# A change to a kernel

A Trainium2 kernel in raw Bass. Each change is traced through the code before it is run; then its result is given, and at the end why.

## The inputs

From the reference program:

~~~python
D_MODEL = 1024
BATCH = 1
SEQ = 512
DEPTH = 1
GDN_HEADS = 8
GDN_DK = 128
GDN_DV = 128
GDN_CONV = 4
CHUNK = 64
SC_WIDTH = D_MODEL
SC_CONV = 3
D_FF_RAW = (8 * D_MODEL + 2) // 3
D_FF = (D_FF_RAW + 255) // 256 * 256
EPS = 1e-6
N_MOD = 6
QK_W = GDN_HEADS * GDN_DK
V_W = GDN_HEADS * GDN_DV
QKV_W = 2 * QK_W + V_W
Q_OFF = 0
K_OFF = Q_OFF + QK_W
V_OFF = K_OFF + QK_W
Z_OFF = V_OFF + V_W
A_OFF = Z_OFF + V_W
BETA_OFF = A_OFF + GDN_HEADS
SCB_OFF = BETA_OFF + GDN_HEADS
SCC_OFF = SCB_OFF + SC_WIDTH
SCX_OFF = SCC_OFF + SC_WIDTH
GA_OFF = SCX_OFF + SC_WIDTH
GB_OFF = GA_OFF + D_MODEL
IN_COLS = GB_OFF + D_MODEL
DEPTH_2 = 2
N_MIXERS = 4
NORM_EPS = 1e-6
ROPE_THETA = 10000.0
HEAD_DIM = 64
NEG_INF = -1e30
POOL_WINDOWS = (2, 4, 8, 16)
POOL_GROUP = D_MODEL // len(POOL_WINDOWS)
DIFF_HEADS = D_MODEL // (2 * HEAD_DIM)
DIFF_SUBLN_EPS = 1e-5
Q_BLOCK = 128
LRU_WIDTH = D_MODEL
LRU_BLOCKS = D_MODEL // HEAD_DIM
LRU_BLOCK_DIM = LRU_WIDTH // LRU_BLOCKS
LRU_CONV = 4
def setup_inputs(seed=0):
    out = dict(first_inputs(seed))
    for name, value in second_inputs(seed + 1).items():
        if name != "x":
            out[name + "_2"] = value
    return out
def setup_inputs(seed=0):
    import zlib
    import numpy as np
    out = dict(_drawn_inputs(seed))
    spreads = {}
    factors = {'norm1_w': 6.455,
     'gdn_norm_w': 64.0,
     'norm2_w': 64.0,
     'diff_lam_q1_2': 4.619,
     'diff_lam_k1_2': 3.298,
     'diff_lam_k2_2': 2.911,
     'ffn_conv_b_2': 4.737,
     'gdn_a_log': 3.138}
    for name, (base, spread) in spreads.items():
        noise = np.random.default_rng([zlib.crc32(name.encode()), seed]).standard_normal(out[name].shape)
        drawn = base * np.exp(spread * noise) if base else spread * noise
        out[name] = jnp.asarray(drawn.astype(out[name].dtype))
    for name, factor in factors.items():
        out[name] = (out[name] * factor).astype(out[name].dtype)
    return out
~~~

## The kernel

This version passes the check below. Parts that the changes do not touch are left out, as marked.

~~~python
from contextlib import ExitStack
import numpy as np
import concourse.bass as bass
from concourse import mybir
F32, F32R, I32 = mybir.dt.float32, mybir.dt.float32r, mybir.dt.int32
ALU = mybir.AluOpType
ACT = mybir.ActivationFunctionType
AX_X = mybir.AxisListType.X
MULT, ADD, SUB = ALU.mult, ALU.add, ALU.subtract
P = 128
T = 512
D = 1024
KD = D // P
NC = T // P
H = 8
FF = 2816
KF = FF // P
UPS = KF // 2
RING = 4
WINDOWS = (2, 4, 8, 16)
# ... lines 21 to 23 left out
EPS = 1e-6
# ... lines 25 to 32 left out
V_BADA, V_BADAF, V_N1, V_N2, V_NF, V_C, V_MIX, V_PSC, V_FIN = 0, 48, 64, 72, 80, 88, 96, 112, 120
V_CONV, V_SCONV, V_GNW, V_SUB = 128, 224, 248, 249
V_FCW = (256, 384)
# ... lines 36 to 42 left out
S_HALF, S_GNW, S_PI2, S_SUB, S_LAM = 0, 1, 2, 3, 4
S_DT = 5
S_MS, S_RSTD, S_KSQ, S_KSS, S_KN = 8, 12, 16, 20, 24
S_EG, S_ELAST, S_ELEFT, S_LEFT, S_OMS, S_ON = 28, 32, 36, 40, 44, 48
S_KB, S_KBEG, S_KDEC, S_G = 52, 56, 60, 64
S_POOL, S_SHSQ, S_SQX = 68, 72, 73
S_OSQ, S_QSQ, S_ADA = 80, 84, 88
S_MAX, S_NEG, S_SUM, S_REC, S_L = 16, 20, 24, 28, 32
W_GAIN, W_CROSS, W_SHIFT, W_SQ = 3, 4, 5, 6
def constants():
# ... lines 53 to 70 left out
    for n in range(NC):
        for g, w in enumerate(WINDOWS):
            first, last = np.maximum(t - w // 2, 0), np.minimum(t + w // 2, T)
            share = (s + P * n >= first) & (s + P * n < last)
            full = share / (last - first).astype(np.float32) - (s + P * n == t)
            lo, hi = band_span(n, g)
            bands[:, n, g, 0:hi - lo] = full[:, lo:hi]
    return tile, masks, bands
def band_span(n, g):
    half = WINDOWS[g] // 2
# ... lines 81 to 84 left out
        self.slot, self.raw = n0 % RING, n0 % 2
        self.before = n0 + step * i
        self.loads = n0 // 2 + (step // 2) * i
    def ahead(self):
        return Tile(self.n0 + RING, self.step, self.i)
class Stage:
    def __init__(self, tile0, tiles, base, banks, times):
        self.tile0, self.tiles, self.base, self.banks, self.times = tile0, tiles, base, banks, times
    def tile(self, t, i):
        return Tile(self.tile0 + t, self.tiles, i) if self.times > 1 else Tile(self.tile0 + t)
    def out(self, j, i):
        b = self.banks[j]
        loop = self.banks.count(b) * i if self.times > 1 else 0
        return b, self.base[b] + self.banks[:j].count(b) + loop
    def after_first(self):
        base = [n + self.banks.count(b) for b, n in enumerate(self.base)]
# ... lines 101 to 104 left out
    def stage(self, tiles, banks, times=1):
        s = Stage(self.tiles, tiles, tuple(self.outs), tuple(banks), times)
        self.tiles += tiles * times
        for b in range(8):
            self.outs[b] += s.banks.count(b) * times
        return s
# ... lines 111 to 130 left out
HEAD_FILL.update(y0=2, v_new0=2, o_turn=4)
# ... lines 132 to 157 left out
def block_kernel(nc, a, out):
    x_kept = nc.dram_tensor("x_kept", (P, KD, T), F32, kind="Internal").ap()
    stream = Stream()
# ... lines 161 to 163 left out
    LAST = stream.stage(12, [0, 1] * 6)
    GATE = stream.stage(8, [0, 1] * 4, 2)
    WO = stream.stage(4, [5, 6, 0, 1], 2)
    UP = [stream.stage(4, [0, 1, 5, 6], UPS)]
    DOWN = [stream.stage(12, [0, 1] * 2, 2)]
    POOLW = stream.stage(2, [5, 6, 0, 1] * 2)
    UP.append(stream.stage(4, [5, 6, 0, 1], UPS))
    DOWN.append(stream.stage(12, [0, 1] * 2, 2))
    ATT_Q = stream.stage(3, [5, 6, 1])
    ATT_0 = stream.stage(3, [0, 1, 0])
    ATT_H = [stream.stage(3, [0, 1, 0] if _h % 2 else [1, 0, 1]) for _h in range(H - 2)]
# ... lines 175 to 185 stand in the diff
    def split_base(r):
# ... lines 187 to 192 stand in the diff
    ctx = ExitStack()
    with ctx:
        place = [(nc.sbuf_base + 511) // 512 * 512]
        def sb(name, shape, dt=F32, at=None):
            size = int(np.prod(shape[1:])) * 4
            off = place[0] if at is None else at
            if at is None:
                place[0] += size
            assert off + size <= nc.sbuf_usable_end, (name, off + size, nc.sbuf_usable_end)
            return nc.alloc_sbuf_tensor_at(name, list(shape), dt, offset=off)
        raw = sb("raw", [P, 2, KD, P])
        w_hi = sb("w_hi", [P, RING, KD, P], F32R)
        w_lo = sb("w_lo", [P, RING, KD, P], F32R)
        x = sb("x", [P, KD, T])
        h_hi_at = place[0]
# ... lines 208 to 214 left out
        vec = sb("vec", [P, 4 * P])
# ... lines 216 to 219 left out
        small = sb("small", [P, 96])
# ... lines 221 to 228 left out
        tmp = sb("tmp", [P, 6, T])
        wide = place[0]
        end = nc.sbuf_usable_end // 512 * 512
        ident, ones = cst[:, C_ID:C_ID + P], cst[:, C_ONE:C_ONE + P]
# ... lines 233 to 257 left out
        act_hi = sb("act_hi", [P, KF, T], F32R, at=wide)
        act_lo = sb("act_lo", [P, KF, T], F32R, at=wide + 2048 * KF)
# ... lines 260 to 264 left out
        at = {n: sb("at_" + n, [P, T], at=wide + 2048 * j) for j, n in enumerate(names)}
        at.update({n: sb("at_" + n, [P, T], at=wide + 4096 * KF + 2048 * j) for j, n in enumerate(("cos", "sin"))})
# ... lines 267 to 269 left out
        at.update({n: sb("at_" + n, [P, T], F32R, at=wide + 2048 * (6 + j)) for j, n in enumerate(split_names)})
        prob = sb("prob", [P, 2, 2, T], at=wide + 2048 * 12)
        a_sb = sb("a_sb", [P, 2, T], at=wide + 2048 * 16)
        at_hi = sb("a_t_hi", [P, NC, T], F32R, at=wide + 2048 * 18)
        at_lo = sb("a_t_lo", [P, NC, T], F32R, at=wide + 2048 * 22)
        ao_hi = sb("ao_hi", [P, H, T], F32R, at=wide + 2048 * 26)
# ... lines 276 to 281 stand in the diff
        y_half, u_half = [ps[0:64, b, 0:2 * P].rearrange("p (n c) -> p n c", n=NC) for b in (4, 6)]
        x_half = ps[0:64, 5, 0:P].rearrange("p (n c) -> p n c", n=NC)
        def part_z(v, p):
            return v[:, T * p:T * p + T]
        def chunks(v):
            return v.rearrange("p (n c) -> p n c", n=NC)
        def part(v, n):
            return v[:, P * n:P * n + P]
        def halves(v, which):
            return v.rearrange("p (n a two c) -> p n a two c", n=NC, a=2, two=2)[:, :, :, which]
        ones_pairs = ones[:, 0:64].rearrange("p (a c) -> p a c", a=2).unsqueeze(1).to_broadcast([P, NC, 2, 32])
# ... lines 293 to 302 left out
        def col4(c):
            return small[:, c:c + NC]
# ... lines 305 to 308 left out
        def col(buf, c):
            return buf[:, c:c + 1] if isinstance(c, int) else buf[:, bass.ds(c, 1)]
# ... lines 311 to 314 left out
        def sem(name):
            return ctx.enter_context(nc.semaphore(name))
        w_landed = [sem("w_landed0"), sem("w_landed1")]
        hi_ready, lo_ready = sem("hi_ready"), sem("lo_ready")
        tile_done = sem("tile_done")
        out_used = {b: sem(f"out_used{b}") for b in (0, 1, 5, 6, 7)}
        cst_in, pack_in, x_in, ab_in = sem("cst_in"), sem("pack_in"), sem("x_in"), sem("ab_in")
        ada_in = [sem(f"ada_in{k}") for k in range(KD)]
        masks_in, x_sq, ada_row, pro_row = sem("masks_in"), sem("x_sq"), sem("ada_row"), sem("pro_row")
        bands_in, pos_in, lam_in_s, out_done = sem("bands_in"), sem("pos_in"), sem("lam_in_s"), sem("out_done")
        pro_pe, pro_act, pro_dve, pro_pool = sem("pro_pe"), sem("pro_act"), sem("pro_dve"), sem("pro_pool")
        x_even, x_odd = sem("x_even"), sem("x_odd")
        ada0_own, ab_act, ab_dve, ab_pe = sem("ada0_own"), sem("ab_act"), sem("ab_dve"), sem("ab_pe")
        mod_ready = sem("mod_ready")
        sq_own, sq_done = sem("sq_own"), sem("sq_done")
        fsq_act, fsq_add = sem("fsq_act"), sem("fsq_add")
        n_pe, n_dve, n_pool, sq_last = sem("n_pe"), sem("n_dve"), sem("n_pool"), sem("sq_last")
        n_t, n_ht, n_hi, h_ready = sem("n_t"), sem("n_ht"), sem("n_hi"), sem("h_ready")
        g_pe, g_dve, g_act, g_pool = sem("g_pe"), sem("g_dve"), sem("g_act"), sem("g_pool")
        cv_act, cv_dve, sc_dve = sem("cv_act"), sem("cv_dve"), sem("sc_dve")
        ada_land = [sem("ada_land0"), sem("ada_land1")]
        ada_own, ada_all = sem("ada_own"), sem("ada_all")
        sc_split, mixed, mix_hi, mix_lo = sem("sc_split"), sem("mixed"), sem("mix_hi"), sem("mix_lo")
        f_act, f_dve, f_hi, f_lo = sem("f_act"), sem("f_dve"), sem("f_hi"), sem("f_lo")
        pl_hi, pl_lo, pl_sq, pl_own = sem("pl_hi"), sem("pl_lo"), sem("pl_sq"), sem("pl_own")
        pl_cross, pl_scaled, pl_sums, pl_mean = sem("pl_cross"), sem("pl_scaled"), sem("pl_sums"), sem("pl_mean")
        pl_rstd, pl_shift, shift_out, pl_z = sem("pl_rstd"), sem("pl_shift"), sem("shift_out"), sem("pl_z")
# ... lines 342 to 349 stand in the diff
        def by_tile(v):
            return v.rearrange("(r p) -> r p", p=P)
        def by_row_tile(v):
            return v.rearrange("j (r p) -> (j r) p", p=P)
        vectors = ((V_C, by_tile(a["c"][0])), (V_BADA, by_tile(a["b_ada"][0])), (V_BADAF, by_tile(a["b_ada_f"])),
                   (V_N1, by_tile(a["norm1_w"][0])), (V_N2, by_tile(a["norm2_w"][0])), (V_NF, by_tile(a["normf_w"])),
                   (V_MIX, by_row_tile(a["mix_norm_2"])), (V_PSC, by_tile(a["pool_scale_2"][0])),
                   (V_FIN, by_tile(a["final_norm_2"])), (V_CONV, by_row_tile(a["gdn_conv_w"][0])),
# ... lines 358 to 366 left out
        w_dn = [rows(w) for w in (a["w_ffn_out"][0], a["ffn_w_down_2"][0], a["ffn_w_down_2"][1])]
# ... lines 368 to 378 left out
        def _(sp):
# ... lines 380 to 451 left out
            with sp.Fori(0, 2) as i:
# ... lines 453 to 455 left out
            with sp.Fori(0, 2) as i:
                for m in range(4):
                    load(WO.tile(m, i), cols(w_o, i * (4 * P) + m * P))
            def feed_forward(f):
                with sp.Fori(0, UPS) as i:
# ... lines 461 to 466 stand in the diff
                            k = min(KD, KF - KD * c)
                            load(DOWN[f].tile(3 * m + c, i), cols(w_dn[f], i * (4 * P) + m * P, KD * c, k), k)
            feed_forward(0)
            for t in range(2):
                tile = POOLW.tile(t, 0)
                sp.wait_ge(lo_ready, tile.before - 1)
                dst = raw[:, tile.raw].rearrange("p (g k e) c -> p (g k) (e c)", g=2, k=2)
                sp.dma_start(dst, pool_w[:, 2 * t:2 * t + 2].rearrange("p g k c -> p (g k) c"))\
                  .then_inc(w_landed[tile.raw], 16)
            sp.wait_ge(tile_done, DOWN[0].tile(9, 1).before + 1)
            sp.dma_start(bands[:], a["const_bands"]).then_inc(bands_in, 16)
            sp.dma_start(pos_i[0:1, :], a["positions_2"].rearrange("(o t) -> o t", o=1)).then_inc(pos_in, 16)
            for n, name in enumerate(("diff_lam_q1_2", "diff_lam_k1_2", "diff_lam_q2_2", "diff_lam_k2_2")):
                sp.dma_start(lam_in[:, n // 2, n % 2], a[name]).then_inc(lam_in_s, 16)
            feed_forward(1)
            for t, which in enumerate((1, 0, 2)):
                load(ATT_Q.tile(t, 0), cols(w_qkv, which * D))
            for h, stage in enumerate([ATT_0] + ATT_H):
                for t, which in enumerate((1, 0, 2)):
                    load(stage.tile(t, 0), cols(w_qkv, (h + 1) * P + which * D))
            for m in range(KD):
                load(ATT_7.tile(m, 0), cols(rows(w_ao), m * P, 0, H - 1), H - 1)
            tile = ATT_WO.tile(0, 0)
            sp.wait_ge(lo_ready, tile.before - 1)
# ... lines 491 to 496 stand in the diff
                    sp.wait_ge(ready, n + 1)
                    sp.dma_start(out_t[:, n, cs], o_tok[:, n, cs]).then_inc(out_done, 16)
            sp.wait_ge(out_done, 16 * KD)
        @block.gpsimd
        def _(pool):
            minus_half = small[:, S_HALF:S_HALF + 1].to_broadcast([P, NC])
# ... lines 503 to 513 left out
            def factor(r):
                pool.wait_ge(n_dve, r + 1)
                nc.gpsimd.tensor_tensor(col4(S_RSTD), col4(S_MS), minus_half, ALU.pow).then_inc(n_pool, 1)
            def sum_seven(stage):
                for m in range(KD - 1):
                    b, before = stage.out(m % 4, m // 4)
                    pool.wait_ge(out_used[b], before + 1)
                    add_square(m)
            pool.wait_ge(pro_dve, 2)
            nc.gpsimd.memset(small[:, S_HALF:S_HALF + 1], -0.5).then_inc(pro_pool, 1)
# ... lines 524 to 532 left out
            def head(h, splits=None):
# ... lines 534 to 564 left out
                nc.gpsimd.tensor_tensor(col4(S_ON), col4(S_OMS), minus_half, ALU.pow).then_inc(g_pool, 1)
# ... lines 566 to 573 left out
            for half in range(2):
                ms = slice(4 * half, 4 * half + 4)
                pool.wait_ge(mixed, 4 * half + 4)
                nc.gpsimd.dma_start(x[:, ms], x_kept[:, ms]).then_inc(x_back[half], 16)
            pool.wait_ge(mix_lo, KD)
            sum_seven(WO)
            factor(N_FFN)
            sum_seven(DOWN[0])
            factor(N_OUT1)
            pool.wait_ge(pl_mean, 1)
            nc.gpsimd.tensor_tensor(col4(S_POOL), col4(S_MS), minus_half, ALU.pow).then_inc(pl_rstd, 1)
            factor(N_FFN0)
            sum_seven(DOWN[1])
            factor(N_ATT)
            def att_head(h):
                pool.wait_ge(t_dve, step(ATT_DVE, "mean", h))
                nc.gpsimd.tensor_tensor(col4(S_ON), col4(S_OMS), minus_half, ALU.pow).then_inc(t_pool, 1)
# ... lines 591 to 598 stand in the diff
                if isinstance(tile.before, int) and tile.before >= N_TILES:
                    return
                act.wait_ge(w_landed[tile.raw], 16 * tile.loads + 16)
                if tile.n0 >= RING:
                    act.wait_ge(tile_done, tile.before - 3)
                nc.scalar.activation(w_hi[:, tile.slot], raw[:, tile.raw], ACT.Copy).then_inc(hi_ready, 1)
            def next_tile(stage, t, i):
                tile = stage.tile(t, i)
                split(tile.ahead())
                act.wait_ge(tile_done, tile.before + 1)
                return stage.out(t, i)
            def weighted(m):
                b, before = DOWN[0].out(m % 4, m // 4)
                act.wait_ge(out_used[b], before + 1)
                nc.scalar.activation(h_hi[:, m], x[:, m], ACT.Copy, scale=col(wsc[:, W_GAIN], m)).then_inc(pl_hi, 1)
                if m >= 3:
                    act.wait_ge(pl_scaled, m - 2)
                nc.scalar.activation(tmp[:, 2 + m % 2] if m else scaled_sq, x[:, m], ACT.Square,
                                     scale=col(wsc[:, 2], m)).then_inc(pl_sq, 1)
            def shifted(m):
                act.wait_ge(n_t, m + 1)
                nc.scalar.activation(x[:, m], tmp[:, 2 + m % 2], ACT.Identity, bias=col(mod, SHF + m)).then_inc(n_ht, 1)
            def shifted_hi(r, shift):
                for m in range(KD):
                    act.wait_ge(n_ht, scaled_base(r) + m + 1)
                    nc.scalar.activation(h_hi[:, m], tmp[:, 2 + m % 4], ACT.Identity, bias=shift(m)).then_inc(n_hi, 1)
            def unnormed_hi(r, gain, m):
                nc.scalar.activation(h_hi[:, m], x[:, m], ACT.Copy, scale=col(vec, gain + m)).then_inc(n_hi, 1)
            def keep_rows(r):
                act.wait_ge(n_pe, 2 * r + 2)
                nc.scalar.activation(sq_tmp[:], bank(3), ACT.Copy).then_inc(rows_out, 1)
            def square(r, m):
                if m >= 6:
                    act.wait_ge(fsq_add, (KD - 2) * DVE_SUMS.index(r) + 1)
                nc.scalar.activation(tmp[:, m % 6], x[:, m], ACT.Square).then_inc(fsq_act, 1)
            def square_last(stage):
# ... lines 635 to 656 stand in the diff
            act.wait_ge(pro_dve, 2)
            act.dma_start(small[0:H, S_DT:S_DT + 1], a["gdn_dt_bias"][0].rearrange("(p o) -> p o", o=1)).then_inc(ab_in, 16)
            act.dma_start(alog[:], a["gdn_a_log"].to_broadcast([P, H])).then_inc(ab_in, 16)
            act.wait_ge(pro_dve, 3)
            nc.scalar.activation(cact[:, 0], vec[:, V_C:V_C + KD], ACT.Tanh, scale=0.5).then_inc(pro_act, 1)
            split(Tile(0))
            split(Tile(1))
            for m in range(1, KD, 2):
                act.wait_ge(pro_pe, m + 2)
                nc.scalar.activation(x[:, m], bank(m), ACT.Copy).then_inc(x_odd, 1)
            for n in range(NC):
                squares = nc.scalar.activation(o_tok[:, n], x_tok[:, n], ACT.Square,
                                               accum_out=small[:, S_SQX + n:S_SQX + n + 1])
            squares.then_inc(x_sq, 1)
            act.wait_ge(pro_row, 1)
            nc.scalar.activation(ada0_sum[0:1, 0:T], bank(4)[0:1], ACT.Copy).then_inc(ada_row, 1)
# ... lines 673 to 676 left out
            def decay_exp():
# ... lines 678 to 680 left out
                nc.scalar.activation(ab[1][:], ab[1][:], ACT.Exp, scale=-1.0).then_inc(ab_act, 1)
                act.wait_ge(ab_in, 32)
                nc.scalar.activation(alog[:], alog[:], ACT.Exp).then_inc(ab_act, 1)
            def conv_tap(stage, t, i, n, hh):
                b, before = stage.out(t, i)
                act.wait_ge(tile_done, stage.tile(t, i).before + 1)
# ... lines 687 to 720 left out
            def head(stage, i, h, late=None):
                more = stage is HEAD
                def ahead(t):
                    split(stage.tile(t, i).ahead())
# ... lines 725 to 732 left out
                for n in range(NC):
                    k_sq = nc.scalar.activation(part(gd["y_t"], n), part(bank(2), n), ACT.Square,
                                                accum_out=small[:, S_KSQ + n:S_KSQ + n + 1])
# ... lines 736 to 751 left out
                for n in range(NC):
                    q_sq = nc.scalar.activation(part(gd["th"], n), part(bank(5), n), ACT.Square, scale=(P * EPS) ** 0.5,
                                                accum_out=small[:, S_QSQ + n:S_QSQ + n + 1])
# ... lines 755 to 792 left out
                for n in range(NC):
                    after_pe(f"o{n}")
                    nc.scalar.activation(part(gd["dia"], n), part(bank(O_BANK[n]), n), ACT.Square,
                                         accum_out=small[:, S_OSQ + n:S_OSQ + n + 1]).then_inc(g_act, 1)
# ... lines 797 to 832 left out
            def rope_tables():
                act.wait_ge(rp_dve, 8)
                nc.scalar.activation(at["sin"][:], tmp[:, 0], ACT.Sin).then_inc(rp_act, 1)
                nc.scalar.activation(tmp[:, 1], tmp[:, 0], ACT.Abs).then_inc(rp_act, 1)
# ... lines 837 to 839 left out
            def feed_forward(f):
                base = 0 if f == 0 else 2 * UPS + 4 * UPS * (f - 1)
                own = 4 * UPS * (f - 1)
                with act.Fori(0, UPS) as i:
                    for j in range(2):
                        if f == 0:
                            b, before = next_tile(UP[f], 2 * j, i)
                            nc.scalar.activation(tmp[:, j], bank(b), ACT.Tanh, scale=0.5).then_inc(f_act, 1)
                        else:
# ... lines 849 to 851 left out
                            nc.scalar.activation(tmp[:, 2 + j], tmp[:, j], ACT.Identity,
                                                 bias=col(vec, 2 * i + (V_FCB + KF * (f - 1) + j)),
                                                 scale=col(vec, 2 * i + (V_FCW[f - 1] + KF + j))).then_inc(f_act, 1)
                            act.wait_ge(f_dve, 4 * i + (own + 2 * j + 2))
                            nc.scalar.activation(tmp[:, j], tmp[:, 2 + j], ACT.Gelu).then_inc(f_act, 1)
                        split(UP[f].tile(2 * j + 1, i).ahead())
                        b, before = UP[f].out(2 * j + 1, i)
                        if f == 0:
                            act.wait_ge(out_used[b], before + 1)
                        else:
                            act.wait_ge(f_gu, 2 * i + (2 * UPS * (f - 1) + j + 1))
# ... lines 863 to 868 stand in the diff
                        square_last(DOWN[f])
                        if f == 1:
                            unnormed_hi(N_ATT, V_MIX + KD, m)
                    split(DOWN[f].tile(n % 12, n // 12).ahead())
                    if f == 0 and n % 3 == 2:
                        weighted(m)
                    if f == 1 and n % 3 == 2 and m < KD - 1:
# ... lines 876 to 885 stand in the diff
            for p in range(2):
                act.wait_ge(pl_shift, p + 1)
                nc.scalar.activation(part_z(shift_z, p), bank(p), ACT.Copy).then_inc(shift_out, 1)
            for m in range(4):
# ... lines 890 to 892 left out
            for n in (2, 3):
                nc.scalar.activation(bands[:, n], bands[:, n], ACT.Copy, scale=small[:, S_POOL + n:S_POOL + n + 1])\
# ... lines 895 to 909 left out
            def rope_swap(stage, t, n):
                act.wait_ge(tile_done, stage.tile(t, 0).before + 1)
# ... lines 912 to 920 left out
            def att_head(stage, h, nxt):
# ... lines 922 to 924 left out
                def exp(q):
# ... lines 926 to 928 left out
                    for c in range(2):
                        s = 2 * (q % 2) + c
                        e = nc.scalar.activation(prob[:, q % 2, c], bank(2 + s), ACT.Exp, bias=small[:, S_NEG + s:S_NEG + s + 1],
                                                 scale=0.125, accum_out=small[:, S_SUM + s:S_SUM + s + 1])
# ... lines 933 to 969 left out
                act.wait_ge(t_dve, step(ATT_DVE, "scale", h))
                nc.scalar.activation(ao_hi[:, h], at["o_n"][:], ACT.Copy).then_inc(t_act, 1)
                if not nxt:
                    split(Tile(after + 8))
            for t, swap in enumerate(("swap", "o_sq")):
                b, before = ATT_Q.out(t, 0)
                act.wait_ge(tile_done, ATT_Q.tile(t, 0).before + 1)
# ... lines 977 to 982 left out
            nc.scalar.activation(at["k_hi"][:], at["rot"][:], ACT.Copy).then_inc(rp_act, 1)
            split(ATT_Q.tile(0, 0).ahead())
            act.wait_ge(rp_dve, ROPE_SETUP + 4)
            nc.scalar.activation(at["q_hi"][:], at["o_n"][:], ACT.Copy).then_inc(rp_act, 1)
            split(ATT_Q.tile(1, 0).ahead())
            act.sem_inc(t_act, 1)
            for h, stage in enumerate([ATT_0] + ATT_H):
                att_head(stage, h, True)
            att_head(ATT_7, H - 1, False)
            for m in range(KD):
                b, before = ATT_WO.out(m, 0)
                act.wait_ge(out_used[b], before + 1)
                unnormed_hi(N_FFN1, V_FFN + KD, m)
                square(N_FFN1, m)
# ... lines 997 to 1003 stand in the diff
                if isinstance(tile.before, int) and tile.before >= N_TILES:
                    return
                dve.wait_ge(hi_ready, tile.before + 1)
                nc.vector.tensor_tensor(w_lo[:, tile.slot], raw[:, tile.raw], w_hi[:, tile.slot].bitcast(F32), SUB)\
                  .then_inc(lo_ready, 1)
            def next_tile(stage, t, i):
                tile = stage.tile(t, i)
                split(tile.ahead())
                dve.wait_ge(tile_done, tile.before + 1)
                return stage.out(t, i)
            def add_square(r, m):
                base = (KD - 2) * DVE_SUMS.index(r)
                dve.wait_ge(fsq_act, KD * DVE_SUMS.index(r) + m + 1)
                if m > 1:
                    dve.wait_ge(fsq_add, base + m - 1)
                nc.vector.tensor_tensor(sq_sum[:], tmp[:, 0] if m == 1 else sq_sum[:], tmp[:, m % 6], ADD).then_inc(fsq_add, 1)
# ... lines 1020 to 1039 left out
            def mean_squares(r):
                dve.wait_ge(n_pe, 2 * r + 1)
                nc.vector.tensor_scalar(col4(S_MS), bank(2)[:, 0:NC], EPS, None, ADD).then_inc(n_dve, 1)
# ... lines 1043 to 1048 left out
            def normed_shift(r, scale, shift, late=None):
                token_factor(r, late)
                def lo(m):
# ... lines 1052 to 1117 left out
            def conv_taps(stage, t, i, n, hh, taps=(1, 2, 3)):
                b, before = stage.out(t, i)
                buf = conv_bufs[n]
# ... lines 1121 to 1180 left out
                def ahead(t):
                    split(stage.tile(t, i).ahead())
# ... lines 1183 to 1392 left out
            sums = ps[0:32, 4, 0:24 * H].rearrange("p (h j b) -> p h j b", h=H, j=6)
# ... lines 1394 to 1456 left out
            def feed_forward(f):
                base = 0 if f == 0 else 2 * UPS + 4 * UPS * (f - 1)
# ... lines 1459 to 1496 left out
                def down():
                    for n in range(KD):
                        m, i = n % 4, n // 4
                        for c in range(2):
                            split(DOWN[f].tile(3 * m + c, i).ahead())
                        last = DOWN[f].tile(3 * m + 2, i)
                        dve.wait_ge(tile_done, last.before + 1)
                        b, before = DOWN[f].out(m, i)
                        if f == 0:
                            nc.vector.scalar_tensor_tensor(x[:, n], bank(b), col(mod, G2 + n), x[:, n], MULT, ADD)\
                              .then_inc(out_used[b], 1)
                            weighted(n, b, before)
                        else:
                            nc.vector.tensor_tensor(x[:, n], x[:, n], bank(b), ADD).then_inc(out_used[b], 1)
                        if f == 1:
                            dve.wait_ge(out_used[b], before + 1)
                            unnormed_lo(N_ATT, V_MIX + KD, n)
                        if n < KD - 1:
                            split(last.ahead())
                def weighted(m, b, before):
                    dve.wait_ge(out_used[b], before + 1)
                    if m:
                        dve.wait_ge(pl_cross, m)
                        nc.vector.scalar_tensor_tensor(cross, x[:, m], col(wsc[:, W_CROSS], m), cross, MULT, ADD).then_inc(pl_cross, 1)
                    else:
                        nc.vector.tensor_scalar(cross, x[:, m], col(wsc[:, W_CROSS], m), None, MULT).then_inc(pl_cross, 1)
                    if m == KD - 1:
                        mean_squares(N_OUT1)
                    weighted_lo(m)
                def weighted_lo(m):
                    dve.wait_ge(pl_hi, m + 1)
                    nc.vector.scalar_tensor_tensor(h_lo[:, m], x[:, m], col(wsc[:, W_GAIN], m), h_hi[:, m].bitcast(F32), MULT, SUB)\
                      .then_inc(pl_lo, 1)
                    if m:
                        dve.wait_ge(pl_sq, m + 1)
                        if m > 1:
                            dve.wait_ge(pl_scaled, m - 1)
# ... lines 1534 to 1540 stand in the diff
            dve.wait_ge(pos_in, 16)
            nc.vector.tensor_copy(pos_f[32:33], pos_i[0:1]).then_inc(rp_dve, 1)
            def z_out(n, p):
                if n < NC - 1:
                    dve.wait_ge(pl_z, (NC - 1) * p + n + 1)
                else:
                    dve.wait_ge(tile_done, POOLW.tile(p, 0).before + 1)
                dve.wait_ge(shift_out, p + 1)
                nc.vector.scalar_tensor_tensor(part_z(z_tok[:, n], p), bank(Z_BANK[n, p]), small[:, S_RSTD + n:S_RSTD + n + 1],
                                               part_z(shift_z, p), MULT, ADD).then_inc(z_ready, 1)
            def outer(m):
                if m >= 2:
                    dve.wait_ge(n_ht, scaled_base(N_OUT1) + m - 1)
                nc.vector.scalar_tensor_tensor(tmp[:, 2 + m % 2], x[:, m], col(wsc[:, 2], m), bank(3), MULT, MULT).then_inc(n_t, 1)
            dve.wait_ge(n_pe, 2 * N_OUT1 + 2)
            dve.wait_ge(n_pool, N_OUT1 + 1)
# ... lines 1557 to 1571 left out
            nc.vector.tensor_scalar(ms, ms, 0.0, EPS, ALU.max, ADD).then_inc(pl_mean, 1)
# ... lines 1573 to 1639 left out
            def att_head(stage, h, nxt):
# ... lines 1641 to 1705 left out
                dve.wait_ge(t_pe, step(ATT_PE, "sums", h))
                nc.vector.tensor_scalar(col4(S_OMS), bank(7)[:, 0:NC], SUBLN_EPS, None, ADD).then_inc(t_dve, 1)
# ... lines 1708 to 1716 left out
                dve.wait_ge(t_act, step(ATT_ACT, "hi", h))
# ... lines 1718 to 1724 left out
            for h, stage in enumerate([ATT_0] + ATT_H):
                att_head(stage, h, True)
            att_head(ATT_7, H - 1, False)
            def attended_in(m):
                b, before = ATT_WO.out(m, 0)
                if m < KD - 1:
                    dve.wait_ge(wo_out, m + 1)
                else:
                    dve.wait_ge(tile_done, ATT_WO.tile(0, 0).before + 1)
                nc.vector.tensor_tensor(x[:, m], x[:, m], bank(b), ADD).then_inc(out_used[b], 1)
# ... lines 1735 to 1746 stand in the diff
                b, before = out
                if not (isinstance(before, int) and before == 0):
                    pe.wait_ge(out_used[b], before)
                return b
            def term(dst, tile, k, hi, lo, first, last):
                nc.tensor.matmul(dst, w_hi[:, tile.slot, k], hi, start=first, stop=False)
                nc.tensor.matmul(dst, w_hi[:, tile.slot, k], lo, start=False, stop=False)
                return nc.tensor.matmul(dst, w_lo[:, tile.slot, k], hi, start=False, stop=last)
            def quarter(stage, t, j, i, q):
                tile = stage.tile(t, i)
                if q == 0:
                    pe.wait_ge(lo_ready, tile.before + 1)
                    open_out(stage.out(j, i))
                for k in (2 * q, 2 * q + 1):
                    last = term(bank(stage.banks[j]), tile, k, h_hi[:, k], h_lo[:, k], k == 0, k == KD - 1)
                if q == 3:
                    last.then_inc(tile_done, 1)
            def product(stage, t, i, hi, lo):
                tile = stage.tile(t, i)
                pe.wait_ge(lo_ready, tile.before + 1)
                b = open_out(stage.out(t, i))
                for k in range(KD):
                    last = term(bank(b), tile, k, hi[:, k], lo[:, k], k == 0, k == KD - 1)
                last.then_inc(tile_done, 1)
            def turn(dst, src, n_rows=P):
                return nc.tensor.transpose(dst, src, ident[0:n_rows, 0:n_rows])
            def product_group(outs, hi, lo, ready, together=KD, between=None):
                pairs = []
                for stage, t in outs:
                    tile = stage.tile(t, 0)
                    pe.wait_ge(lo_ready, tile.before + 1)
                    pairs.append((tile, open_out(stage.out(t, 0))))
                for k in range(together):
                    pe.wait_ge(ready[0], ready[1] + k + 1)
                    for tile, b in pairs:
                        last = term(bank(b), tile, k, hi[:, k], lo[:, k], k == 0, k == KD - 1)
                        if k == KD - 1:
                            last.then_inc(tile_done, 1)
                for n, (tile, b) in enumerate(pairs):
                    if between is not None and n < 2:
                        between(n)
                    for k in range(together, KD):
                        if n == 0:
                            pe.wait_ge(ready[0], ready[1] + k + 1)
                        last = term(bank(b), tile, k, hi[:, k], lo[:, k], False, k == KD - 1)
# ... lines 1792 to 1797 left out
            def sums(r, between=None):
                if r in POOL_SUMS:
                    pe.wait_ge(sq_done, (KD - 1) * (POOL_SUMS.index(r) + 1))
                else:
                    pe.wait_ge(fsq_add, (KD - 2) * (DVE_SUMS.index(r) + 1))
                for n in range(NC):
                    nc.tensor.matmul(bank(2)[:, n:n + 1], part(sq_sum, n), inv_d_col, start=n == 0, stop=False, skip_group_check=True)
                if between is not None:
                    between(0)
                if r in POOL_SUMS:
                    pe.wait_ge(sq_last, POOL_SUMS.index(r) + 1)
                else:
                    pe.wait_ge(fsq_act, KD * (DVE_SUMS.index(r) + 1))
                last_sq = tmp[:, 5 if r in POOL_SUMS else (KD - 1) % 6]
                for n in range(NC):
                    s = nc.tensor.matmul(bank(2)[:, n:n + 1], part(last_sq, n), inv_d_col, start=False, stop=True, skip_group_check=True)
                s.then_inc(n_pe, 1)
# ... lines 1815 to 1998 left out
            def feed_forward(f, r):
# ... lines 2000 to 2006 left out
                def down(m, i):
                    b = open_out(DOWN[f].out(m, i))
                    for c in range(3):
                        tile = DOWN[f].tile(3 * m + c, i)
                        pe.wait_ge(lo_ready, tile.before + 1)
                        pe.wait_ge(f_lo, KF * f + min(KD * (c + 1), KF))
                        for k in range(min(KD, KF - KD * c)):
                            n = KD * c + k
                            last = term(bank(b), tile, k, act_hi[:, n], act_lo[:, n], n == 0, n == KF - 1)
                        last.then_inc(tile_done, 1)
                if f < 2:
                    with pe.Fori(0, 2) as i:
# ... lines 2019 to 2035 stand in the diff
                tile = POOLW.tile(p, 0)
                pe.wait_ge(lo_ready, tile.before + 1)
                if p:
                    b7, before7 = DOWN[0].out(3, 1)
                    pe.wait_ge(out_used[b7], before7 + 1)
                else:
                    b6, before6 = DOWN[0].out(2, 1)
                    pe.wait_ge(out_used[b6], before6 + 1)
                for g in (0, 1):
                    for k in (0, 1):
# ... lines 2046 to 2048 left out
                        last = z_term(dst, tile, g, k, rows_hi, rows_lo)
                last.then_inc(pl_shift, 1)
# ... lines 2051 to 2056 left out
            def z_piece(n, p):
# ... lines 2058 to 2064 left out
                for g in (0, 1):
                    for k in (0, 1):
                        c = 4 * p + 2 * g + k
                        dst = bank(Z_BANK[n, p])[:, 2 * P * g:2 * P * g + 2 * P]
                        last = z_term(dst, tile, g, k, part(h_hi[:, c], n), part(h_lo[:, c], n))
# ... lines 2070 to 2088 left out
            for m in range(KD):
# ... lines 2090 to 2092 left out
                for n in range(NC):
                    lo, hi = band_span(n, g)
                    last = nc.tensor.matmul(bank(b)[:, lo:hi], part(z_tok[:, n], m), bands[:, n, g, 0:hi - lo],
# ... lines 2096 to 2106 left out
            def last_projection(m):
                tile = ATT_WO.tile(0, 0)
                b = open_out(ATT_WO.out(m, 0))
                last = term(bank(b), tile, m, ao_hi[:, H - 1], ao_lo[:, H - 1], True, True)
                last.then_inc(wo_out if m < KD - 1 else tile_done, 1)
            def projection(m, k):
# ... lines 2113 to 2118 left out
                last = term(bank(ATT_7.banks[m]), tile, k, ao_hi[:, k], ao_lo[:, k], k == 0, k == H - 2)
# ... lines 2120 to 2126 left out
            def att_head(stage, h, nxt):
# ... lines 2128 to 2171 left out
                fill("sums")
# ... lines 2173 to 2175 left out
            for h, stage in enumerate([ATT_0] + ATT_H):
                att_head(stage, h, True)
            att_head(ATT_7, H - 1, False)
            pe.wait_ge(lo_ready, ATT_WO.tile(0, 0).before + 1)
            pe.wait_ge(t_dve, step(ATT_DVE, "lo", H - 1))
# ... lines 2181 to 2188 stand in the diff
    from concourse import mybir as _mybir
    from concourse.bass_utils import run_bass_kernel_spmd as _run
    nc = _bacc.Bacc("TRN2", target_bir_lowering=False, num_devices=1)
    arrays = {name: _np.ascontiguousarray(v) for name, v in inputs.items() if _np.size(v)}
    tile, masks, bands = constants()
    arrays.update(const_tile=tile, const_masks=masks, const_bands=bands)
    aps = {name: nc.dram_tensor(name, v.shape, _mybir.dt.from_np(v.dtype), kind="ExternalInput").ap()
           for name, v in arrays.items()}
    out = nc.dram_tensor("out", (1, T, D), F32, kind="ExternalOutput").ap()
# ... lines 2198 to 2200 left out
~~~

## The check

Each version is built for the chip and then run in the instruction-level simulator with its race detector on. The run must end, and the outputs must be finite and agree with the reference within bounds. A version can fail by a data race, a semaphore race, a deadlock, NaN or inf, wrong values, a read of memory that it has not written, or a refusal by the build. The simulator fills memory that was never written with NaN and refuses most reads of bytes that still belong to an earlier tile.

## Change 1, to the kernel above

~~~diff
--- before.py
+++ after.py
@@ -175,11 +175,11 @@
     ATT_7 = stream.stage(8, [1, 0] * 4)
     ATT_WO = stream.stage(1, [1, 0] * 4)
     UP.append(stream.stage(4, [5, 6, 0, 1], UPS))
-    DOWN.append(stream.stage(12, [0, 1] * 2, 2))
+    TOK_DOWN = stream.stage(KF, [])
     N_TILES = stream.tiles
-    N_MIX, N_FFN, N_OUT1, N_FFN0, N_ATT, N_FFN1, N_OUT2 = range(7)
+    N_MIX, N_FFN, N_OUT1, N_FFN0, N_ATT, N_FFN1 = range(6)
     SPLIT_NORMS = (N_MIX, N_FFN, N_FFN0, N_ATT, N_FFN1)
-    POOL_SUMS = (N_FFN, N_OUT1, N_ATT, N_OUT2)
+    POOL_SUMS = (N_FFN, N_OUT1, N_ATT)
     DVE_SUMS = (N_FFN0, N_FFN1)
     SCALED_NORMS = (N_MIX, N_FFN, N_OUT1)
     LATE_NORMS = (N_FFN0, N_ATT, N_FFN1)
@@ -187,6 +187,8 @@
         return KD * SPLIT_NORMS.index(r)
     def scaled_base(r):
         return KD * SCALED_NORMS.index(r)
+    TOK_BANK = ((2, 3, 4, 7), (5, 6, 0, 1))
+    TOGETHER = 3
     AB_LINKS = 26
     O_BANK = (3, 5, 3, 5)
     Z_BANK = {(0, 0): 4, (1, 0): 7, (2, 0): 5, (3, 0): 6, (0, 1): 0, (1, 1): 1, (2, 1): 4, (3, 1): 7}
@@ -276,6 +278,7 @@
         ao_lo = sb("ao_lo", [P, H, T], F32R, at=wide + 2048 * 34)
         lam_in = masks[0:1, 0:2].rearrange("o c (e d) -> o c e d", e=2)
         o_tok = sb("o_tok", [P, NC, D], at=h_hi_at)
+        fin_gain = sb("fin_gain", [P, D], at=h_hi_at + 16384)
         ps = ctx.enter_context(nc.psum_tensor("ps", [P, 8, T], F32))
         def bank(b):
             return ps[:, b, :]
@@ -342,8 +345,9 @@
         z_ready, bands_ready = sem("z_ready"), sem("bands_ready")
         t_pe, t_dve, t_act, t_pool = sem("t_pe"), sem("t_dve"), sem("t_act"), sem("t_pool")
         rp_pe, rp_act, rp_dve = sem("rp_pe"), sem("rp_act"), sem("rp_dve")
-        fin_pe, fin_act, fin_x = sem("fin_pe"), sem("fin_act"), sem("fin_x")
-        fin_half, fin_dve, rows_out, rope_rows = sem("fin_half"), sem("fin_dve"), sem("rows_out"), sem("rope_rows")
+        fin_pe, fin_sq, fin_gain_in = sem("fin_pe"), sem("fin_sq"), sem("fin_gain_in")
+        fin_own, fin_wide, fin_ms, fin_rstd = sem("fin_own"), sem("fin_wide"), sem("fin_ms"), sem("fin_rstd")
+        fin_dve, fin_act, rows_out, rope_rows = sem("fin_dve"), sem("fin_act"), sem("rows_out"), sem("rope_rows")
         f_gu = sem("f_gu")
         wo_out, pl_out = sem("wo_out"), sem("pl_out")
         x_saved, x_back = sem("x_saved"), [sem("x_back0"), sem("x_back1")]
@@ -461,6 +465,8 @@
                     for j in range(2):
                         load(UP[f].tile(2 * j, i), cols(w_up[f], i * (2 * P) + j * P))
                         load(UP[f].tile(2 * j + 1, i), cols(w_up[f], i * (2 * P) + (FF + j * P)))
+                if f == 2:
+                    return
                 with sp.Fori(0, 2) as i:
                     for m in range(4):
                         for c in range(3):
@@ -491,6 +497,15 @@
             sp.dma_start(raw[:, tile.raw], w_ao[(H - 1) * P:H * P, :].rearrange("p (m c) -> p m c", c=P))\
               .then_inc(w_landed[tile.raw], 16)
             feed_forward(2)
+            for t in range(KF):
+                tile, half, pair = TOK_DOWN.tile(t, 0), t // UPS, t % UPS
+                if t == 7:
+                    sp.wait_ge(tile_done, TOK_DOWN.tile0)
+                    sp.dma_start(fin_gain[:], a["final_norm_2"].rearrange("(o d) -> o d", o=1).to_broadcast([P, D]))\
+                      .then_inc(fin_gain_in, 16)
+                sp.wait_ge(lo_ready, tile.before - 1)
+                sp.dma_start(raw[:, tile.raw].rearrange("p (k e) c -> p k (e c)", k=2),
+                             w_dn[2][:, 2 * pair:2 * pair + 2, T * half:T * half + T]).then_inc(w_landed[tile.raw], 16)
             for n in range(NC):
                 for half, ready in enumerate((fin_dve, fin_act)):
                     cs = slice(T * half, T * half + T)
@@ -591,8 +606,10 @@
             for h in range(H):
                 att_head(h)
             factor(N_FFN1)
-            sum_seven(DOWN[2])
-            factor(N_OUT2)
+            for n in range(NC):
+                pool.wait_ge(fin_ms, n + 1)
+                nc.gpsimd.tensor_tensor(small[:, S_RSTD + n:S_RSTD + n + 1], small[:, S_MS + n:S_MS + n + 1],
+                                        small[:, S_HALF:S_HALF + 1], ALU.pow).then_inc(fin_rstd, 1)
         @block.scalar
         def _(act):
             def split(tile):
@@ -635,22 +652,27 @@
                 b, before = stage.out(3, 1)
                 act.wait_ge(out_used[b], before + 1)
                 nc.scalar.activation(tmp[:, 5], x[:, KD - 1], ACT.Square).then_inc(sq_last, 1)
-            def final_weighted(m):
-                if m >= 4:
-                    act.wait_ge(fin_pe, m - 3)
-                b, before = DOWN[2].out(m % 4, m // 4)
-                act.wait_ge(out_used[b], before + 1)
-                nc.scalar.activation(tmp[:, m % 4], x[:, m], ACT.Copy, scale=col(vec, V_FIN + m)).then_inc(fin_x, 1)
-            def first_half():
-                act.wait_ge(fin_pe, 4)
+            def out_squares(half, n):
+                if half == 0:
+                    act.wait_ge(tile_done, TOK_DOWN.tile(UPS - 1, 0).before + 1)
+                else:
+                    act.wait_ge(fin_pe, n + 1)
+                c = (S_OSQ, S_QSQ)[half] + n
+                nc.scalar.activation(tmp[:, n], bank(TOK_BANK[half][n]), ACT.Square, accum_out=small[:, c:c + 1]).then_inc(fin_sq, 1)
+            def scaled_half(n):
+                act.wait_ge(fin_wide, NC + n + 1)
+                act.wait_ge(fin_rstd, n + 1)
+                nc.scalar.activation(o_tok[:, n, T:2 * T], o_tok[:, n, T:2 * T], ACT.Copy,
+                                     scale=small[:, S_RSTD + n:S_RSTD + n + 1]).then_inc(fin_act, 1)
+            def token_down():
+                for t in range(KF):
+                    split(TOK_DOWN.tile(t, 0).ahead())
+                    if t == UPS:
+                        for n in range(NC):
+                            out_squares(0, n)
                 for n in range(NC):
-                    nc.scalar.activation(o_tok[:, n, 0:T], bank(3 + n), ACT.Copy).then_inc(fin_half, 1)
-            def second_half():
-                act.wait_ge(fin_pe, KD)
-                act.wait_ge(n_pool, N_OUT2 + 1)
-                for n in range(NC):
-                    nc.scalar.activation(o_tok[:, n, T:2 * T], bank(3 + n), ACT.Copy, scale=small[:, S_RSTD + n:S_RSTD + n + 1])\
-                      .then_inc(fin_act, 1)
+                    out_squares(1, n)
+                    scaled_half(n)
             act.dma_start(cst[:], a["const_tile"]).then_inc(cst_in, 16)
             for first, src in vectors[:9]:
                 act.dma_start(pack[first % P:first % P + src.shape[0], first // P, :], src).then_inc(pack_in, 16)
@@ -863,6 +885,9 @@
                         nc.scalar.activation(dyn(act_hi, 2 * i + j), tmp[:, 4 + j], ACT.Copy).then_inc(f_hi, 1)
                 if f == 1:
                     rope_tables()
+                if f == 2:
+                    token_down()
+                    return
                 for n in range(24):
                     m = n // 3
                     if n == 23:
@@ -876,10 +901,6 @@
                         b, before = DOWN[f].out(m % 4, m // 4)
                         act.wait_ge(out_used[b], before + 1)
                         unnormed_hi(N_ATT, V_MIX + KD, m)
-                    if f == 2 and n % 3 == 2:
-                        final_weighted(m)
-                        if m == 4:
-                            first_half()
             act.wait_ge(mod_ready, 5)
             shifted_hi(N_FFN, lambda m: col(mod, SH2 + m))
             feed_forward(0)
@@ -997,7 +1018,6 @@
             split(ATT_WO.tile(0, 0).ahead())
             keep_rows(N_FFN1)
             feed_forward(2)
-            second_half()
         @block.vector
         def _(dve):
             def split(tile):
@@ -1534,7 +1554,32 @@
                         nc.vector.tensor_tensor(scaled_sq, scaled_sq, tmp[:, 2 + m % 2], ADD).then_inc(pl_scaled, 1)
                 if f == 1:
                     rope_tables()
-                down()
+                if f == 2:
+                    token_down()
+                else:
+                    down()
+            def token_down():
+                def wide(half, n):
+                    dve.wait_ge(fin_sq, NC * half + n + 1)
+                    cs = slice(T * half, T * half + T)
+                    nc.vector.tensor_tensor(o_tok[:, n, cs], bank(TOK_BANK[half][n]), fin_gain[:, cs], MULT).then_inc(fin_wide, 1)
+                for t in range(KF):
+                    split(TOK_DOWN.tile(t, 0).ahead())
+                    if t == UPS:
+                        dve.wait_ge(fin_gain_in, 16)
+                        for n in range(NC):
+                            wide(0, n)
+                        nc.vector.tensor_scalar(col4(S_OMS), col4(S_OSQ), 1.0 / D, EPS, MULT, ADD).then_inc(fin_own, 1)
+                for n in range(NC):
+                    dve.wait_ge(fin_sq, NC + n + 1)
+                    dve.wait_ge(fin_own, 1)
+                    nc.vector.scalar_tensor_tensor(small[:, S_MS + n:S_MS + n + 1], small[:, S_QSQ + n:S_QSQ + n + 1], 1.0 / D,
+                                                   small[:, S_OMS + n:S_OMS + n + 1], MULT, ADD).then_inc(fin_ms, 1)
+                    wide(1, n)
+                    dve.wait_ge(fin_wide, n + 1)
+                    dve.wait_ge(fin_rstd, n + 1)
+                    nc.vector.tensor_scalar(o_tok[:, n, 0:T], o_tok[:, n, 0:T], small[:, S_RSTD + n:S_RSTD + n + 1], None, MULT)\
+                      .then_inc(fin_dve, 1)
             normed_shift(N_FFN, lambda m: col(wsc[:, 1], m), lambda m: col(mod, SH2 + m), WO.tile(3, 1).ahead())
             feed_forward(0)
             split(DOWN[0].tile(11, 1).ahead())
@@ -1735,12 +1780,6 @@
             unnormed(N_FFN1, V_FFN + KD, attended_in, (ATT_WO.tile(0, 0).ahead(),))
             dve.wait_ge(rows_out, 3)
             feed_forward(2)
-            mean_squares(N_OUT2)
-            dve.wait_ge(n_pool, N_OUT2 + 1)
-            dve.wait_ge(fin_half, NC)
-            for n in range(NC):
-                nc.vector.tensor_scalar(o_tok[:, n, 0:T], o_tok[:, n, 0:T], small[:, S_RSTD + n:S_RSTD + n + 1], None, MULT)\
-                  .then_inc(fin_dve, 1)
         @block.tensor
         def _(pe):
             def open_out(out):
@@ -2019,17 +2058,42 @@
                         for m in range(4):
                             down(m, i)
                 else:
-                    for n in range(KD):
-                        down(n % 4, n // 4)
-                        if n:
-                            final_turn(n - 1)
-            def final_turn(m):
-                pe.wait_ge(fin_x, m + 1)
-                if m == 4:
-                    pe.wait_ge(fin_half, NC)
-                for n in range(NC):
-                    t = turn(part(bank(3 + n), m % 4), part(tmp[:, m % 4], n))
-                t.then_inc(fin_pe, 1)
+                    token_down()
+            def token_down():
+                def token_terms(half, n, pair):
+                    tile, b = TOK_DOWN.tile(UPS * half + pair, 0), TOK_BANK[half][n]
+                    w = [buf[:, tile.slot].rearrange("p (k e) c -> p k (e c)", k=2) for buf in (w_hi, w_lo)]
+                    for e in range(2):
+                        k = 2 * pair + e
+                        hi, lo = part(act_hi[:, k], n), part(act_lo[:, k], n)
+                        nc.tensor.matmul(bank(b), hi, w[0][:, e], start=False, stop=False, skip_group_check=True)
+                        nc.tensor.matmul(bank(b), lo, w[0][:, e], start=False, stop=False, skip_group_check=True)
+                        last = nc.tensor.matmul(bank(b), hi, w[1][:, e], start=False, stop=k == KF - 1, skip_group_check=True)
+                    return last
+                def ready(half, pair):
+                    pe.wait_ge(lo_ready, TOK_DOWN.tile(UPS * half + pair, 0).before + 1)
+                    pe.wait_ge(f_lo, 2 * KF + 2 * pair + 2)
+                for half in range(2):
+                    for b in TOK_BANK[half]:
+                        if half:
+                            pe.wait_ge(out_used[b], TOK_DOWN.base[b])
+                    for n, b in enumerate(TOK_BANK[half]):
+                        for m in range(4):
+                            nc.tensor.matmul(part(bank(b), m), part(x[:, 4 * half + m], n), ident, start=m == 0, stop=False,
+                                             is_transpose=True, skip_group_check=True)
+                    apart = UPS - TOGETHER if half else UPS
+                    for pair in range(apart):
+                        ready(half, pair)
+                        for n in range(NC):
+                            last = token_terms(half, n, pair)
+                        last.then_inc(tile_done, 1)
+                    if half:
+                        for pair in range(apart, UPS):
+                            ready(half, pair)
+                        for n in range(NC):
+                            for pair in range(apart, UPS):
+                                last = token_terms(half, n, pair)
+                            last.then_inc(fin_pe, 1)
             norm(N_FFN)
             feed_forward(0, N_FFN)
             def shift_products(p):
@@ -2181,8 +2245,6 @@
             for m in range(KD):
                 last_projection(m)
             feed_forward(2, N_FFN1)
-            sums(N_OUT2)
-            final_turn(KD - 1)
 def kernel(**inputs):
     import numpy as _np
     import concourse.bacc as _bacc
~~~

### Trace

1. Hunks in order.
- Stream: DOWN[2] becomes `TOK_DOWN`, KF = 22 tiles, no banks; N_OUT2 goes.
- `TOK_BANK = ((2,3,4,7),(5,6,0,1))`, `TOGETHER = 3`.
- `fin_gain` [P, D] at h_hi_at + 16384.
- New semaphores: fin_sq, fin_gain_in, fin_own, fin_wide, fin_ms, fin_rstd.
- SP: 22 weight loads into `raw`; fin_gain load at t = 7.
- Pool: pow of S_MS columns into S_RSTD.
- ACT: `out_squares`, `scaled_half`, `token_down`; final_weighted and both halves go.
- DVE: `wide`, S_OMS, S_MS, scaling of o_tok[:, n, 0:T].
- PE: transposes of x into the banks, then `token_terms`; `sums(N_OUT2)` and `final_turn` go.

2. Shapes. UPS = 11. Tile t has half t // 11 and pair t % 11. The load moves 2 × 512 values per partition, and a raw slot holds 8 × 128 = 1024. With k = 2, `(e c)` is 4 × 128 = 512. k = 2·pair + e runs 0..21. The matmul takes lhsT act[:, k] token block n [128 ff, 128 tokens] and rhs [128 ff, 512], giving one bank of [tokens, 512]. The transposes put x[:, 4·half + m] block n at columns 128m of the same bank. The layouts agree. Both product operands are F32R.

3. Ring counts. Let t0 = TOK_DOWN.tile0.
- ACT splits tile t0+t+4 after `tile_done >= t0+t+1`. PE raises tile_done for t = 0..10 (half 0) and t = 11..18 (half 1, apart = 8), ending at t0+19.
- The last real split is t = 17 (tile t0+21), which needs t0+18. For t ≥ 18 the N_TILES test returns early.
- Tiles t0+19..21 use three of four slots. PE reads them last and nothing refills them.
- SP's last wait is `lo_ready >= t0+20`, which is reachable.
- t0 could change raw parity only for TOK_DOWN itself, and `loads = n0 // 2` follows n0.
No wait outruns its counter.

4. `f_lo >= 2*KF + 2*pair + 2`: 46 at pair 0, 66 at pair 10. The old form `KF*f + min(...)` also ends at 66, so the base agrees.

5. Written-bits. m = 0 has start=True; m = 1..3 and all products have start=False. The Trainium skill, PSUM — Partial Sum Buffer, states that first_mm clears the bits of the whole bank, that later matmuls overwrite where the bit is clear, and that an fp32 transpose sets its bits. So m = 1..3 overwrite, and the products add onto x. Only narrow transposes are said never to accumulate; x is F32. The residual is correct.

6. Half 1 banks 5, 6, 0, 1. `pe.wait_ge(out_used[b], TOK_DOWN.base[b])` covers every earlier staged output, the UP[2] readers included. x[:, 4..7] was finished before UP[2] and is no longer written. Those four banks are safe.

7. Half 0 banks 2, 3, 4, 7: is there a wait before the transposes? The wait sits under `if half:`, so half 0 has none. `ready(0, 0)` comes only after the 16 transposes. These writes therefore follow the last UP[2] product with only the orders PE gained up to the end of UP[2].
- Bank 2: read by `mean_squares`, then n_dve, Pool factor, n_pool, then PE's row step counted in `n_pe >= 2r+2`. That chain passes through PE before UP[2] ends.
- Banks 4 and 7: the last attention readers precede `pe.wait_ge(t_dve, step(ATT_DVE, "lo", H-1))`.
- Bank 3: `keep_rows(N_FFN1)` on ACT copies `bank(3)` into sq_tmp and raises rows_out. DVE waits `rows_out >= 3` before feed_forward(2). PE reuses UP banks 5, 6, 0, 1 on each of 11 trips with `open_out` waiting on out_used from those DVE consumers. The bank 3 read is thereby ordered before the new write.
The UP[2] consumer lines are left out. With rows kept in sq_tmp, no printed line reads banks 2, 3, 4, 7 during UP[2].

8. Reads of half 0 banks. ACT `out_squares(0, n)` waits `tile_done >= t0+11`, raised by the last matmul of pair 10. The Trainium skill, TensorE: Matmul & The Clock Gate, states matmuls end in program order, so all four banks are complete. DVE `wide(0, n)` waits `fin_sq >= n+1`, after ACT has left that bank. Meanwhile ACT is on bank n+1 and PE is on 5, 6, 0, 1, so no two engines share a bank. In half 1, ACT waits `fin_pe >= n+1` and DVE waits `fin_sq >= 4+n+1`. PE has by then moved to later banks.

9. `tmp[:, n]` as ACT scratch, n = 0..3. UP[2] uses tmp 0..5 on ACT and DVE. The first new write follows tile_done t0+11, which follows `f_lo >= 66`, the end of the UP work. Is tmp[:, n] written twice by ACT without order? Half 1's write waits fin_pe, but PE never waits on fin_sq. Between the two writes ACT splits tiles t0+16..21. `scaled_half(0)` waits fin_wide 5, which follows fin_sq 5, and that covers n ≥ 1. For n = 0 the chain is: DVE `wide(0, 0)` waits fin_sq 1, its later split raises lo_ready for t0+16..21, PE waits on those in `ready`, then fin_pe, then ACT. The second write is ordered after the first.

10. fin_gain and o_tok. o_tok is 4 × 1024 × 4 = 16384 bytes at h_hi_at, the size of h_hi [8, 512]. fin_gain takes the next 4096 bytes. The allocation there is left out; it is at most part of the h buffers. The load waits `tile_done >= t0`, after all UP[2] products that read h_hi and h_lo. DVE waits `fin_gain_in >= 16` before the first read. o_tok writes begin after fin_sq 1, also past t0. Every o_tok column is written by `wide` before it is scaled.

11. Statistics.
- S_OMS reads S_OSQ 80..83 after `wide(0, 3)` waited fin_sq 4. It forms sum/1024 + EPS.
- S_MS[n] waits `fin_sq >= 5+n` and `fin_own >= 1`, then adds S_QSQ/1024.
- Pool waits fin_ms n+1 and raises fin_rstd. All its operands are SBUF.
- Squares are taken before the gain, as the norm needs.
- Does accum_out add onto old column contents? The Trainium skill says only that results add into the engine's accumulator. `head` writes the same columns once per head without any printed clear, which matches a fresh sum per instruction.

12. Tail by hand. For n = 0: fin_pe 1, fin_sq 5, fin_ms 1, fin_wide 5, fin_rstd 1, then DVE scales 0:T (`fin_wide >= 1` covers its own write) and ACT scales T:2T (`fin_wide >= 5`). For n = 3: fin_sq 8, fin_wide 8, fin_rstd 4. ACT issues out_squares(1, n+1) after scaled_half(n), whose waits depend only on fin_sq 5+n. No cycle forms. Each new semaphore has one incrementing engine. SP sends eight stores and waits for 128 = 16·KD.

13. Removed waits. sum_seven(DOWN[2]), square_last for f = 2 and sums(N_OUT2) leave together. POOL_SUMS keeps its first three indices. Two semaphores leave and six arrive, a net gain of four; the visible count is near 110. `wide` has one PSUM input, which is legal.

14. Weighing. No printed line yields a fault. The riskiest new access is the unwaited write of banks 2, 3, 4, 7. It is closed by `dve.wait_ge(rows_out, 3)` and the out_used waits of UP[2]. Next comes accumulation onto transposed x, closed by `start=m == 0` on fp32 data. The forecast is a pass, with residual risk in the omitted UP lines.

Verdict before the run: it passes the check (chance of passing: 70 in 100).

### Result

The version passed the check. It also gave the right result on a Trainium2 chip.

## Why change 1 passed

A near version failed with a data race:

~~~text
PsumBankConflict: PSUM bank conflict (core 0): DVE READ(ps) and the earlier Activation READ(ps) both use PSUM bank 2, partitions 0-31, and nothing orders them: the earlier instruction is Activation instruction #1129 and engine DVE is only synchronized with Activation instructions through #1128.
Prior Instruction I-3098 : ACT Activation wait:S[tile_done]>=323 out=[dt.float32@tmp_72_set:[[3072, 128], [1, 512]], dt.float32@small_64_set+80:[[96, 128], [1, 1]]] in=[dt.float32@ps_set+1024:[[4096, 128], [1, 512]], 0, 1, 0] func=ActivationFunctionType.Square  update:S[fin_sq]++1
[cut]
~~~

From that version to this one:

~~~diff
--- before.py
+++ after.py
@@ -1561,8 +1561,5 @@
             def token_down():
                 def wide(half, n):
-                    if half == 0:
-                        dve.wait_ge(tile_done, TOK_DOWN.tile(UPS - 1, 0).before + 1)
-                    else:
-                        dve.wait_ge(fin_pe, n + 1)
+                    dve.wait_ge(fin_sq, NC * half + n + 1)
                     cs = slice(T * half, T * half + T)
                     nc.vector.tensor_tensor(o_tok[:, n, cs], bank(TOK_BANK[half][n]), fin_gain[:, cs], MULT).then_inc(fin_wide, 1)
@@ -1573,12 +1570,11 @@
                         for n in range(NC):
                             wide(0, n)
-                        dve.wait_ge(fin_sq, NC)
                         nc.vector.tensor_scalar(col4(S_OMS), col4(S_OSQ), 1.0 / D, EPS, MULT, ADD).then_inc(fin_own, 1)
                 for n in range(NC):
-                    wide(1, n)
                     dve.wait_ge(fin_sq, NC + n + 1)
                     dve.wait_ge(fin_own, 1)
                     nc.vector.scalar_tensor_tensor(small[:, S_MS + n:S_MS + n + 1], small[:, S_QSQ + n:S_QSQ + n + 1], 1.0 / D,
                                                    small[:, S_OMS + n:S_OMS + n + 1], MULT, ADD).then_inc(fin_ms, 1)
+                    wide(1, n)
                     dve.wait_ge(fin_wide, n + 1)
                     dve.wait_ge(fin_rstd, n + 1)
~~~

The weakest place was the evacuation of the `TOK_BANK` banks, which two engines read: ACT in `out_squares` and DVE in `wide`. The Trainium skill, PSUM — Partial Sum Buffer, states that two engines on one bank and quadrant collide, reads against reads included.

`dve.wait_ge(fin_sq, NC * half + n + 1)` keeps them apart. ACT raises `fin_sq` on the Square that reads `bank(TOK_BANK[half][n])`, values 1..4 for half 0 and 5..8 for half 1, so DVE reads a bank only after ACT has left it.

In the near version `wide` waited on `tile_done` for half 0 and on `fin_pe` for half 1, the same waits as ACT. Both engines were ordered after PE but not against each other. The message names bank 2, which is `TOK_BANK[0][0]`, and I-3098, the Square with `tile_done >= 323`, accumulator at `small` offset 80 (`S_OSQ`), raising `fin_sq`: this is `out_squares(0, 0)`. The DVE reader is likely `wide(0, 0)`; its line is cut. Message and skill page agree. Half 1 had the same gap (not run that far).

The dropped `dve.wait_ge(fin_sq, NC)` is covered by `wide(0, 3)`, which waits for 4.

The trace in hindsight. Step 8 decided it: it found `fin_sq >= n+1` and `fin_sq >= 4+n+1` separating ACT and DVE on each bank. Step 14 did not rank that access among the riskiest. Step 7 rested on the left-out UP[2] consumers and attention lines, step 10 on the left-out allocation after `h_hi_at`, step 11 on an inference about `accum_out`. The simulator's pass settles the ordering of the unwaited half 0 transposes and of the `fin_gain` load for the checker; the right result on the chip supports accumulation onto transposed `x` (step 5) and fresh sums per instruction (step 11).

To carry over. When a change has ScalarE and VectorE both read one PSUM bank and quadrant, check that one is ordered after the other's read of that bank, by a wait on its completion semaphore or by a chain of waits through another engine, for example; each waiting only on the same matmul's semaphore leaves the two reads unordered.
